# A change to a kernel

A Trainium2 kernel in raw Bass. Each change is traced through the code before it is run; then its result is given, and at the end why.

## The inputs

From the reference program:

~~~python
D_MODEL = 1024
BATCH = 1
SEQ = 512
DEPTH = 2
DEC_BATCH = 1
DEC_SEQ = 1024
PAST_LEN = 128
EPS = 1e-6
N_EVEN = (DEPTH + 1) // 2
N_ODD = DEPTH // 2
W_A = D_MODEL
S5_GROUP = 16
S5_GROUPS = W_A // S5_GROUP
S5_STATE = 64
MLA_HEADS = D_MODEL // 128
MLA_NOPE = 128
MLA_ROPE = 64
MLA_V = 128
W_B = MLA_HEADS * MLA_V
Q_LORA = (3 * D_MODEL) // 8
KV_LORA = D_MODEL // 4
ROPE_THETA = 10000.0
Q_BLOCK = 128
MLA_SCALE = (MLA_NOPE + MLA_ROPE) ** -0.5
W_C = D_MODEL
MLSTM_HEADS = 4
MLSTM_DH = W_C // MLSTM_HEADS
CONV_WIDTH = 3
CONV_PAD = CONV_WIDTH // 2
W_D = D_MODEL
GLA_HEADS = 4
GLA_DK_TOTAL = W_D // 2
GLA_DK = GLA_DK_TOTAL // GLA_HEADS
GLA_DV = W_D // GLA_HEADS
GATE_RANK = 16
GATE_TAU = 16.0
CHUNK = 64
EVEN_SPLITS = (W_A, W_A, Q_LORA, KV_LORA, MLA_ROPE, W_B)
IN_EVEN = sum(EVEN_SPLITS)
ODD_SPLITS = (W_C, W_C, W_C, W_C, 4 * MLSTM_HEADS, GLA_DK_TOTAL, GLA_DK_TOTAL, W_D, W_D, 2 * GATE_RANK)
IN_ODD = sum(ODD_SPLITS)
F32 = jnp.float32
~~~

## The kernel

This version passes the check below. Parts that the changes do not touch are left out, as marked.

~~~python
from contextlib import ExitStack
import math
import numpy as np
import concourse.bass as bass
from concourse import mybir
F32 = mybir.dt.float32
F32R = mybir.dt.float32r
ALU = mybir.AluOpType
ACT = mybir.ActivationFunctionType
AX_X = mybir.AxisListType.X
AX_XY = mybir.AxisListType.XY
P = 128
D = 1024
KT = D // P
LP, LS = 512, 1024
T = LP + LS
# ... lines 17 to 22 left out
QL, KVL, ROPE = 384, 256, 64
CW = QL + KVL + ROPE
HEADS, NOPE, VD = 8, 128, 128
MLA_SCALE = (NOPE + ROPE) ** -0.5
G5, GC, ST = 64, 16, 64
CH = 8
NCS, NCP = LS // CH, LP // CH
IN_ODD = 7216
O_U, O_V, O_O, O_Z, O_G, O_Q, O_K, O_VD, O_ZD, O_LR = 0, 1024, 2048, 3072, 4096, 4112, 4624, 5136, 6160, 7184
MH, MD = 4, 256
# ... lines 33 to 38 left out
class Stage:
# ... lines 40 to 45 left out
    def over(self):
# ... lines 47 to 57 left out
    def sb(self, name, shape, dt=F32):
        return self.ctx.enter_context(self.nc.sbuf_tensor(f"{self.tag}_{name}", shape, dt))
    def ps(self, name, shape):
        return self.ctx.enter_context(self.nc.psum_tensor(f"{self.tag}_{name}", shape, F32))
    def sem(self, name):
        self.sems.append(self.ctx.enter_context(self.nc.semaphore(f"{self.tag}_{name}")))
        return self.sems[-1]
# ... lines 65 to 75 left out
class GluStart:
    CHUNK = (1, 2, 0)
    F0 = 4
    AHEAD = 12
    def __init__(self, nc, d, outer):
# ... lines 81 to 88 left out
        self.raw_in = [outer.sem(f"raw_in{u}") for u in range(4)]
        self.first_in = [outer.sem(f"first_in{k}") for k in range(KT)]
        self.ghi_done, self.glo_done, self.whi_done, self.w_ready, self.grp_done = (
            outer.sem(x) for x in ("ghi_done", "glo_done", "whi_done", "w_ready", "grp_done"))
# ... lines 93 to 106 left out
class AttentionStart:
    KC = 5
    def __init__(self, nc, outer):
# ... lines 110 to 119 stand in the diff
            eng.wait_ge(self.y_out[k], 16 * 6 * D // W256 // 4)
def even_front(nc, d, after):
    NPAIR = G5 // 2
    Q = 2 * NPAIR
    TC = CH * GC
    NC = NCS + NCP
# ... lines 126 to 140 left out
    NG = len(order)
# ... lines 142 to 152 left out
    with Stage(nc, "ef") as s:
# ... lines 154 to 164 left out
        warm = s.sb("warm", [P, 2])
# ... lines 166 to 203 left out
        after.bank = pb
        const_in, s5_in, warm_set, warm_done = (s.sem(x) for x in ("const_in", "s5_in", "warm_set", "warm_done"))
# ... lines 206 to 222 left out
        with s.block() as block:
            @block.sync
            def _(sp):
# ... lines 226 to 260 left out
                def lag_load(b):
# ... lines 262 to 264 left out
                    for t in range(CH):
                        at = (CH - 1 - t) * GC
                        sp.dma_start(wt[t * GC:(t + 1) * GC, :, :],
                                     d["lagrow"][4 * b:4 * b + 4, :, at:at + TC].rearrange("g c n -> c g n")).then_inc(wt_in, 16)
                w_load(0)
                x_load(0)
                sp.dma_start(ident[:, :], d["ident"][:, :]).then_inc(const_in, 16)
                sp.dma_start(gcol[:, :], d["pre_col"][0]).then_inc(const_in, 16)
# ... lines 273 to 305 left out
                for k in range(KT):
                    sp.dma_start(after.wraw[:, k, :], after.w[k, :, :, 0:W256]).then_inc(after.first_in[k], 16)
# ... lines 308 to 314 left out
            def _(pool):
# ... lines 316 to 328 left out
                pool.memset(warm[:, :], 1.0).then_inc(warm_set, 1)
# ... lines 330 to 353 left out
                for k in range(KT):
                    pool.wait_ge(after.whi_done, k + 1)
                    pool.tensor_tensor(grouped(after.wlo[:, k:k + 1, :]), by_group(after.wraw[:, k:k + 1, :]),
                                       grouped(after.whi[:, k:k + 1, :]).bitcast(F32), ALU.subtract).then_inc(after.w_ready, 1)
            @block.scalar
            def _(act):
# ... lines 360 to 396 left out
                def block_diag(b):
# ... lines 398 to 400 left out
                    for h in range(2):
                        r = slice(64 * h, 64 * h + 64)
                        for x, sign in enumerate((1.0, -1.0)):
                            one = bp[r, x, 0, 0, TC - GC:TC]
                            both = bass.AP(one.tensor, one.offset, [one.ap[0], (TC + GC, 2), (TC, 2), (1, GC)])
                            act.activation(bbd[b % 2][r, x, :, :, h * GC:(h + 1) * GC], both, ACT.Copy, scale=sign).then_inc(bbd_done, 1)
# ... lines 407 to 502 left out
            def _(dve):
# ... lines 504 to 645 left out
                def turns(b):
# ... lines 647 to 649 left out
                    for dr in range(2):
                        at = slice(NCP, NC) if dr == 0 else slice(0, NCS)
# ... lines 652 to 748 left out
                for k in range(KT):
                    dve.wait_ge(after.ghi_done, k + 1)
                    tt(after.glo[:, k, :], after.raw[k % 4][:, :], after.ghi[:, k, :].bitcast(F32), ALU.subtract).then_inc(after.glo_done, 1)
            @block.tensor
            def _(pe):
# ... lines 754 to 784 left out
                def lag(b):
# ... lines 786 to 790 left out
                    for x in range(2):
                        for dr in range(2):
                            for j in range(2):
                                at = 64 * dr + 32 * j
# ... lines 795 to 813 left out
                def chunk_out(b):
# ... lines 815 to 819 left out
                    for j in range(2):
# ... lines 821 to 823 left out
                        for x in range(2):
                            for dr in range(2):
                                at = GC * (1 - dr)
# ... lines 827 to 833 left out
                pe.wait_ge(const_in, 32)
# ... lines 835 to 868 left out
                for f in range(after.F0):
                    pe.wait_ge(after.w_ready, f + 1)
                    pe.wait_ge(after.glo_done, f + 1)
                    for h in range(2):
                        after.product(pe, f, h)
def glu(nc, d, start, after):
    NW, NG, KC = D // W256, 6, 5
    TG = NW * NG
    chunk, F0 = start.CHUNK, start.F0
    order = [(0, h, c) for c in chunk for h in range(2)] + [(t, h, c) for t in range(1, NW) for h in range(2) for c in chunk]
    NORM, SQUARE = (8, 12, 18), (3, 7, 13)
    with Stage(nc, "gl") as s:
# ... lines 881 to 884 left out
        cf = [s.sb(f"cf{u}", [P, KC, 512]) for u in range(2)]
# ... lines 886 to 890 left out
        s.sb("gap", [P, 424])
# ... lines 892 to 911 left out
        def cut(c):
            return slice(c * 512, (c + 1) * 512)
        def made(t, h):
            return KT + 2 * (t - 1) + h + 1 if t else KT
        with s.block() as block:
            @block.sync
            def _(sp):
# ... lines 919 to 921 left out
                def latents(i):
                    if i >= 2:
                        sp.wait_ge(cf_out[i % 2], 16)
                    sp.dma_start(cf[i % 2][:, :, :], d["q2"][0:KC * P, cut(chunk[i])].rearrange("(k p) t -> p k t", p=P)).then_inc(cf_in[i % 2], 16)
# ... lines 926 to 943 left out
                for g in range(4, TG):
# ... lines 945 to 949 left out
                    if g - 5 in NORM:
                        i = NORM.index(g - 5)
                        sp.wait_ge(cn_done, KC * (i + 1))
                        sp.dma_start(d["q2"][0:KC * P, cut(chunk[i])].rearrange("(k p) t -> p k t", p=P), cf[i % 2][:, :, :]).then_inc(cf_out[i % 2], 16)
                        if i == 0:
                            latents(2)
                    if g == TG - 2:
                        sp.wait_ge(grp_done, 3 * NG)
                        sp.wait_ge(w_ready, made(2, 1))
                        for u, done in enumerate((after.first_in, after.second_in)):
# ... lines 960 to 966 stand in the diff
                    sp.wait_ge(cf_out[u], 32 - 16 * u)
            @block.gpsimd
# ... lines 969 to 986 left out
            def _(act):
# ... lines 988 to 1001 left out
                def square(i):
# ... lines 1003 to 1005 left out
                    act.activation(sq[:, :, :], cf[i % 2][:, :, :], ACT.Square).then_inc(sq_done, 1)
# ... lines 1007 to 1039 left out
            def _(dve):
# ... lines 1041 to 1045 left out
                def normed(i):
                    a = acc[i % 2]
                    for x, n in enumerate((QL, KVL)):
                        dve.wait_ge(ss_mm, 2 * i + x + 1)
                        dve.tensor_scalar(a[:, cut(x)], a[:, cut(x)], 1.0 / n, EPS, ALU.mult, ALU.add).then_inc(ms_done, 1)
# ... lines 1051 to 1059 left out
                def joined(g):
                    t, h, c = order[g]
                    k = 2 * t + h
                    dve.wait_ge(glo_done, (chunk.index(c) + 1) * KT)
# ... lines 1064 to 1081 left out
            def _(pe):
                def squares(i):
# ... lines 1084 to 1088 left out
                    for x, k in enumerate((0, 3)):
                        pe.matmul(acc[i % 2][:, cut(x)], ones[:, :], sq[:, k, :], start=True, stop=True).then_inc(ss_mm, 1)
# ... lines 1091 to 1122 left out
def attention(nc, d, ahead, start):
    KC = 5
    STEPS = 12 * HEADS
    chunk = (1, 2, 0)
# ... lines 1127 to 1149 left out
    opening = [("k", 0, 1), ("q", 0, 1), ("r", 0, 1), ("k", 0, 2), ("q", 0, 2), ("r", 0, 2)]
# ... lines 1151 to 1164 left out
    roped = {x: i for i, x in enumerate([x for x in opening if x[0] == "r"])}
    with Stage(nc, "at") as s:
        chi, clo = s.sb("chi", [P, KC, T], F32R), s.sb("clo", [P, KC, T], F32R)
# ... lines 1168 to 1170 left out
        assert ahead.bytes <= 4 * (2 * KC * T + 2 * KC * P + 3 * 4 * VD)
        ident = s.sb("ident", [P, P])
        st = [s.sb(f"st{u}", [P, 4]) for u in range(3)]
# ... lines 1174 to 1185 stand in the diff
            rhi, rlo = ([o_.sb(f"{x}{u}", [P, 3, P], F32R) for u in range(2)] for x in ("rhi", "rlo"))
        qrr = s.sb("qrr", [P, T])
        zb, y = ([s.sb(f"{x}{u}", [P, 256]) for u in range(3)] for x in ("zb", "y"))
        pr = [s.sb(f"pr{u}", [P, LS]) for u in range(3)]
        pth, ptl = ([s.sb(f"{x}{u}", [P, LS // P, 2, P], F32R) for u in range(2)] for x in ("pth", "ptl"))
# ... lines 1191 to 1198 stand in the diff
            s.sem(x) for x in ("hw_in", "hhi_done", "hlo_done", "vw_in", "vhi_done", "vlo_done", "rhi_done", "rlo_done"))
        rw_in = [s.sem(f"rw_in{u}") for u in range(2)]
        pj_mm, ph_done, pl_done, rope_mm, sign_set, swap_done, rope_mul, rope_done = (
            s.sem(x) for x in ("pj_mm", "ph_done", "pl_done", "rope_mm", "sign_set", "swap_done", "rope_mul", "rope_done"))
# ... lines 1203 to 1205 left out
            s.sem(x) for x in ("sc_done", "mx_done", "nm_done", "exp_done", "rs_done", "pr_done", "tr_done", "hi_done",
                               "lo_done", "o_done", "y_done"))
# ... lines 1208 to 1214 stand in the diff
            return slice(c * 512, (c + 1) * 512)
        def table(x, c):
            if c == 0:
                return rope[:, x, :].rearrange("p (t n) -> p t n", t=CH)[:, :, 0:NCP]
            return rope[:, x, (c - 1) * 512:c * 512].rearrange("p (t n) -> p t n", t=4)
        def by_position(x, c):
            return x.rearrange("p (t n) -> p t n", t=4 if c else CH)
        def target(x, hi):
# ... lines 1223 to 1225 left out
            return {"q": (qnl, qnh), "k": (knl, knh)}[kind][hi][:, cut(c)]
# ... lines 1227 to 1231 left out
        with s.block() as block:
            @block.sync
            def _(sp):
# ... lines 1235 to 1240 left out
                def value_weights(p):
# ... lines 1242 to 1244 left out
                    for j in range(2):
                        at = (2 * (2 * p + j) + 1) * P
                        sp.dma_start(vraw[:, :, j, :], wkv[:, :, at:at + P]).then_inc(vw_in, 16)
                def rope_weights(p):
# ... lines 1249 to 1258 stand in the diff
                    sp.dma_start(d["qr"][p * P:(p + 1) * P, cut(c)], r1[i % 2][:, :]).then_inc(rope_out[i % 2], 16)
                def query_rope(h):
                    if h:
                        sp.wait_ge(qr_hi, 2 * h)
                        sp.wait_ge(qr_done, 2 * h)
                    for x in range(2):
                        at = h // 2 * P + 64 * x + 32 * (h % 2)
                        for a in range(2):
                            sp.dma_start(qrr[64 * a + 32 * x:64 * a + 32 * x + 32, :], d["qr"][at:at + 32, :]).then_inc(qr_in, 16)
# ... lines 1268 to 1281 left out
                rope_weights(1)
                start.stored(sp, (2, 3))
# ... lines 1284 to 1290 stand in the diff
                rope_weights(2)
                for p in range(4):
                    for c in chunk:
                        rope_store(p, c)
                    if p == 0:
                        for u in range(2):
                            sp.wait_ge(rope_out[u], 16 * (2 - u))
                        sp.wait_ge(over, 1)
                        query_rope(0)
# ... lines 1300 to 1302 left out
                for n in range(STEPS + 6):
                    h, r = divmod(n, 12)
                    if h + 1 < HEADS and r == 2:
                        head_weights(h + 1)
                        query_rope(h + 1)
# ... lines 1308 to 1321 left out
            def _(pool):
# ... lines 1323 to 1332 left out
                def rope_low(p):
                    u = p % 2
                    pool.wait_ge(rhi_done, p + 1)
# ... lines 1336 to 1341 stand in the diff
                    pool.tensor_copy(krh[:, t], kr2[:, 0, t]).then_inc(kr_hi, 1)
                    pool.wait_ge(kr_hi, i + 1)
                    pool.tensor_tensor(krl[:, t], kr2[:, 0, t], krh[:, t].bitcast(F32), ALU.subtract).then_inc(kr_split, 1)
                def query_split(h, long):
                    t = slice(LP, T) if long else slice(0, LP)
# ... lines 1347 to 1353 left out
                head_low(0)
                start.stored(pool, (2, 3))
# ... lines 1356 to 1366 stand in the diff
                        query_split(h, False)
                    if r == 6 and h + 1 < HEADS:
                        head_low(h + 1)
                    if r == 7 and h % 2 == 1 and h + 1 < HEADS:
                        value_low((h + 1) // 2)
                    if r == 8 and h + 1 < HEADS:
                        query_split(h + 1, True)
            @block.scalar
            def _(act):
                def first_high(x, k):
                    act.wait_ge(start.first_in, 16)
                    act.activation(chi[:, k, cut(chunk[0])], cf[0][:, k, :], ACT.Copy).then_inc(chi_done, 1)
                def latent_high(i):
                    act.wait_ge(third_in if i == 2 else start.second_in, 16)
                    act.activation(chi[:, :, cut(chunk[i])], cf[i % 2][:, :, :], ACT.Copy).then_inc(chi_done, 1)
                def head_high(h):
# ... lines 1383 to 1385 left out
                    else:
                        act.wait_ge(start.head_in, 32)
                    act.activation(hhi[:, :, :], (hraw if h else start.hraw)[:, :, :], ACT.Copy).then_inc(hhi_done, 1)
                def value_high(p):
                    act.wait_ge(vw_in, 32 * (p + 1))
                    if p:
# ... lines 1392 to 1398 stand in the diff
                def rope_swap(x):
                    i = roped[x]
                    act.wait_ge(rope_mm, i + 1)
                    if i >= 2:
                        act.wait_ge(rope_done, i - 1)
                    for a in range(2):
                        of, to = slice(64 * (1 - a), 64 * (2 - a)), slice(64 * a, 64 * (a + 1))
                        act.activation(r2[i % 2][to, :], ring[slot[x] % 3][of, :], ACT.Copy, scale=sign[of, :]).then_inc(swap_done, 1)
                def project_high(x):
                    act.wait_ge(pj_mm, made[x])
                    act.wait_ge(*reader(x))
                    act.activation(target(x, True), ring[slot[x] % 3][:, :], ACT.Copy).then_inc(ph_done, 1)
                def exponent(n):
# ... lines 1412 to 1415 left out
                    act.activation(pr[u][:, 0:ln], sc[n % 2][:, 0:ln], ACT.Exp, bias=st[u][:, 1:2],
                                   scale=MLA_SCALE, accum_out=st[u][:, 2:3]).then_inc(exp_done, 1)
                def scaled(n):
                    u, ln = n % 3, tile_of(n)[2][1]
                    act.wait_ge(rs_done, n + 1)
                    act.activation(pr[u][:, 0:ln], pr[u][:, 0:ln], ACT.Copy, scale=st[u][:, 3:4]).then_inc(pr_done, 1)
# ... lines 1422 to 1431 left out
                rope_high(0)
                latent_high(1)
# ... lines 1434 to 1449 stand in the diff
                            rope_high(x[1] + 2)
# ... lines 1451 to 1460 stand in the diff
                        turned_high(n - 2, 0)
                    if 1 <= n < STEPS + 1:
                        scaled(n - 1)
                    if n >= 2 and parts(n - 2) == 2:
# ... lines 1465 to 1470 stand in the diff
                            head_high(h + 1)
                        if r == 6 and h % 2 == 1 and h + 1 < HEADS:
                            value_high((h + 1) // 2)
# ... lines 1474 to 1476 left out
            def _(dve):
                tt = dve.tensor_tensor
                def first_low(x, k):
                    t = cut(chunk[0])
                    dve.wait_ge(chi_done, x + 1)
                    tt(clo[:, k, t], cf[0][:, k, :], chi[:, k, t].bitcast(F32), ALU.subtract).then_inc(clo_done, 1)
                def latent_low(i):
# ... lines 1484 to 1497 stand in the diff
                    u = i % 2
                    if i >= 2:
                        dve.wait_ge(rope_out[u], 16 * (i // 2))
                    dve.wait_ge(swap_done, 2 * i + 2)
                    if i >= 2:
                        dve.wait_ge(rope_done, i - 1)
                    tt(by_position(r1[u][:, :], c), by_position(ring[slot[x] % 3][:, :], c), table(0, c), ALU.mult).then_inc(rope_mul, 1)
                    tt(by_position(r2[u][:, :], c), by_position(r2[u][:, :], c), table(1, c), ALU.mult).then_inc(rope_mul, 1)
                    dve.wait_ge(rope_mul, 2 * i + 2)
                    tt(r1[u][:, :], r1[u][:, :], r2[u][:, :], ALU.add).then_inc(rope_done, 1)
                def project_low(x):
                    dve.wait_ge(ph_done, made[x])
                    dve.wait_ge(*reader(x))
                    tt(target(x, False), ring[slot[x] % 3][:, :], target(x, True).bitcast(F32), ALU.subtract).then_inc(pl_done, 1)
                def peak(n):
                    b, ln = st[n % 3], tile_of(n)[2][1]
# ... lines 1514 to 1516 left out
                    dve.tensor_reduce(b[:, 0:1], sc[n % 2][:, 0:ln], AX_X, ALU.max).then_inc(mx_done, 1)
# ... lines 1518 to 1538 left out
                dve.memset(sign, 1.0).then_inc(sign_set, 1)
                dve.wait_ge(sign_set, 1)
                for a in (0, 96):
# ... lines 1542 to 1561 stand in the diff
                            dve.wait_ge(rope_out[u], 96)
                    if 1 <= n < STEPS + 1:
                        inverse(n - 1)
                    if 2 <= n < STEPS + 2:
# ... lines 1566 to 1571 stand in the diff
                        gated((n - 5) // 2)
                    if n < STEPS:
                        for x in fillers(n):
                            project_low(x)
# ... lines 1576 to 1578 left out
            def _(pe):
# ... lines 1580 to 1596 left out
                def project(x):
# ... lines 1598 to 1607 left out
                    else:
                        pe.wait_ge(hlo_done, h + 1)
                        pe.wait_ge(clo_done, 1 if kind == "k" and c == chunk[0] else chunk.index(c) + 2)
                        ks = range(3) if kind == "q" else range(3, KC)
                        mm = sums(out[:, :], [((hhi[:, k, :], hlo[:, k, :]), (chi[:, k, cut(c)], clo[:, k, cut(c)])) for k in ks])
                    mm.then_inc(pj_mm, 1)
                def rope_group(x):
                    _, p, c = x
                    pe.wait_ge(rlo_done, p + 1)
                    pe.wait_ge(clo_done, chunk.index(c) + 2)
                    free(x)
                    sums(ring[slot[x] % 3][:, :],
                         [((rhi[p % 2][:, k, :], rlo[p % 2][:, k, :]), (chi[:, k, cut(c)], clo[:, k, cut(c)])) for k in range(3)]).then_inc(rope_mm, 1)
                def scores(n, c):
                    h, t, (t0, ln) = tile_of(n)
                    r = n % 12
                    q = slice(t * P, (t + 1) * P)
                    if c == 0:
# ... lines 1626 to 1641 stand in the diff
                    pe.matmul(out, qnl[:, q], knh[:, k], start=False, stop=False)
                    pe.matmul(out, qr[:, q], krh[:, k], start=False, stop=False)
                    mm = pe.matmul(out, qr[:, q], krl[:, k], start=False, stop=True)
# ... lines 1645 to 1653 left out
                def values(m, half):
                    h, t, (t0, ln) = tile_of(2 * m)
                    nb = ln // P
                    if half == 0:
                        pe.wait_ge(lo_done, before(2 * m + 2))
                        if m % 6 == 0:
                            pe.wait_ge(pl_done, made["v", h // 2, 5])
                        elif m % 6 == 4:
# ... lines 1662 to 1674 stand in the diff
                    for g in range(2):
                        if n < STEPS and g < parts(n):
# ... lines 1677 to 1682 stand in the diff
                        for x in fillers(n):
                            project(x)
class FirstPass:
    NT1 = 3
    KO = 2 * D // P
    def __init__(self, nc, outer, tag, w_out, yt, even):
# ... lines 1689 to 1700 left out
                s.sb("gap", [P, 4 * D])
# ... lines 1702 to 1708 left out
        self.raw_in = [outer.sem(f"raw_in{u}") for u in range(3)]
        self.p_in = [outer.sem(f"p_in{u}") for u in range(4)]
        self.whi_done, self.wlo_done, self.phi_done, self.plo_done = (
            outer.sem(x) for x in ("whi_done", "wlo_done", "phi_done", "plo_done"))
        self.loaded, self.made = (2, 1) if even else (5, 2)
        if not even:
            self.y_out = [outer.sem(f"y_out{u}") for u in range(4)]
# ... lines 1716 to 1747 left out
class OddStart:
    NT0 = 4
    def __init__(self, outer):
        self.x_in = [outer.sem(f"x_in{u}") for u in range(4)]
        self.x1_done = [outer.sem(f"x1_done{u}") for u in range(2)]
        self.x1_total = [0, 0]
        (self.sq_done, self.ms_done, self.rt_done, self.rs_done, self.xn_done, self.tp_done, self.hf_done, self.hi_done,
         self.lo_done) = (outer.sem(x) for x in ("sq_done", "ms_done", "rt_done", "rs_done", "xn_done", "tp_done", "hf_done",
                                                 "hi_done", "lo_done"))
        self.w_in, self.whi_done, self.wlo_done, self.grp_done = (
            outer.sem(x) for x in ("w_in", "whi_done", "wlo_done", "grp_done"))
        self.w23_in = {k: outer.sem(f"w{k}_in") for k in (2, 3)}
class CellStart:
    G0 = 5
    CHUNK = (1, 2, 0)
    def __init__(self, nc, outer):
# ... lines 1764 to 1773 left out
            s.sb("gap", [P, 64])
            self.ahi, self.alo = (s.sb(x, [P, 2, T], F32R) for x in ("ahi", "alo"))
        self.w_in, self.wt_mm, self.wth_done, self.wtl_done, self.m_mm, self.mh_done, self.ml_done = (
            outer.sem(x) for x in ("w_in", "wt_mm", "wth_done", "wtl_done", "m_mm", "mh_done", "ml_done"))
        self.ahi_done, self.alo_done, self.grp_done, self.mb_in, self.mask_in = (
            outer.sem(x) for x in ("ahi_done", "alo_done", "grp_done", "mb_in", "mask_in"))
        self.a_in = [outer.sem(f"a_in{i}") for i in range(3)]
# ... lines 1781 to 1799 left out
def out_projection(nc, d, tag, pre, post, segments, even, odd=None):
# ... lines 1801 to 1810 left out
    with Stage(nc, tag) as s:
# ... lines 1812 to 1838 left out
        const_in = s.sem("const_in")
# ... lines 1840 to 1862 left out
        def half(m, b):
            return KO + 2 * (m - NT1) + b
        with s.block() as block:
            @block.sync
            def _(sp):
                def tile(m):
                    for b in range(2):
                        j = half(m, b)
                        if j - 3 < KO:
                            sp.wait_ge(wlo_done, j - 2)
                        else:
                            sp.wait_ge(ylo_done, j - 2 - KO)
                        sp.dma_start(raw[j % 3][:, :].rearrange("p (k t) -> p k t", k=KO // 2),
                                     yt[:, order[b * KT]:order[b * KT] + KT, m * P:(m + 1) * P]).then_inc(raw_in[j % 3], 16)
# ... lines 1877 to 1882 left out
                for i in range(pre.loaded, KO):
# ... lines 1884 to 1887 left out
                    if i == 5:
                        sp.dma_start(gain[:, :], post.partition_broadcast(P)).then_inc(const_in, 16)
# ... lines 1890 to 1993 left out
            def _(dve):
                def scale(i):
                    st = hss[i % 2]
# ... lines 1997 to 2016 left out
                for x, out, m in segs:
                    u = m % 2
                    st = ss[u]
# ... lines 2020 to 2098 left out
def odd_front(nc, d, start, cell):
# ... lines 2100 to 2110 left out
    NG = len(order)
# ... lines 2112 to 2155 left out
    with Stage(nc, "of") as s:
# ... lines 2157 to 2170 left out
        s.sb("gap", [P, 32 + 192])
# ... lines 2172 to 2174 left out
        sb_ = s.sb("sb", [P, NT, GV])
# ... lines 2176 to 2186 left out
        st = [small[:, 108 + 4 * u:112 + 4 * u] for u in range(2)]
# ... lines 2188 to 2218 left out
        const_in, mask_in = s.sem("const_in"), s.sem("mask_in")
# ... lines 2220 to 2972 left out
def mlstm(nc, d, ahead, start):
    NC, CW_ = LS // W256, W256
# ... lines 2975 to 2977 left out
    chunk, G0, NG = start.CHUNK, start.G0, 6
# ... lines 2979 to 3014 left out
    with Stage(nc, "mh") as s:
        qh, ql = (s.sb(x, [P, 2, T], F32R) for x in ("qh", "ql"))
        s.sb("mb0", [P, 2, LS])
        at = s.sb("at", [P, 2, 6, MD])
# ... lines 3019 to 3021 left out
        s.sb("gap", [P, 3 * D - 32])
# ... lines 3023 to 3028 left out
        st = small[:, 384:432].rearrange("p (a n) -> p a n", a=4)
# ... lines 3030 to 3068 left out
        def half(b):
# ... lines 3070 to 3072 left out
        with s.block() as block:
# ... lines 3074 to 3212 left out
            def _(act):
# ... lines 3214 to 3243 left out
                def exps(k):
# ... lines 3245 to 3249 left out
                    cf, cb = cs[:, h, 0, n, 0:1], cs[:, h, 0, n, 1:2]
# ... lines 3251 to 3367 left out
            def _(dve):
# ... lines 3369 to 3437 left out
                def last_scale(i):
                    dve.wait_ge(rt_done, 2 * MH + i)
                    dve.reciprocal(st[:, 3, i:i + 1], st[:, 2, i:i + 1]).then_inc(rs_done, 1)
# ... lines 3441 to 3512 left out
            def _(pe):
# ... lines 3514 to 3601 left out
                def products(g):
# ... lines 3603 to 3615 left out
                    for dr, js in ((0, range(0, i + 1)), (1, range(i, nb))):
                        out = pf[g % 2][:, dr, 0:MD + 2]
                        at_ = (i + 1) * P if dr == 0 else i * P
                        over = sample and 0 <= seg - 1 + dr < NC - 1
# ... lines 3620 to 3679 left out
def even_layer(nc, d):
# ... lines 3681 to 3685 left out
    sems["gx"].over()
    ahead = FirstPass(nc, sems["ex"], "ew", d["e_w_out"], d["yt"], True)
    attention(nc, d, ahead, attention_start)
    sems["ay"].over()
    odd_start = OddStart(sems["ox"])
    even_out_projection(nc, d, ahead, odd_start)
    sems["ex"].over()
    cell_start = CellStart(nc, sems["mx"])
    odd_front(nc, d, odd_start, cell_start)
    sems["ox"].over()
    ahead = FirstPass(nc, sems["oy"], "ow", d["o_w_out"], d["yt"], False)
    mlstm(nc, d, ahead, cell_start)
    sems["mx"].over()
# ... lines 3699 to 3714 left out
SCRATCH = {
    "u_s": (NCS, G5, CH, GC), "u_p": (NCP, G5, CH, GC),
    "za": (D, T), "zb": (D, T), "cq": (T, CW), "gt": (D, T), "yt": (2 * D, T), "x1": (T, D),
    "qn": (HEADS * NOPE, T), "qr": (HEADS * ROPE, T), "kn": (HEADS * NOPE, T), "kr": (P, T), "v": (T, HEADS * VD),
    "uc": (D, T), "tmo": (T, 5 * D), "qkd": (D, T), "at": (D, T), "lagrow": (G5, GC, 15 * GC), "cpow": (8, P, 2 * 2 * 4 * (CH + 1) * GC), "utd": (G5 // 2, P, 2 * (NCS + NCP)),
    "hst": (8, P, 2 * 2 * 4 * (NCS + NCP)), "gg": (P, T), "mrow": (8, T), "q2": (D, T), "k2": (D, T),
}
def constants():
    i = np.arange(P)
    pos = np.concatenate([np.arange(LP), np.arange(LS)]).astype(np.float32)
    inv = (np.float32(10000.0) ** (-np.arange(0, ROPE, 2, dtype=np.float32) / np.float32(ROPE))).astype(np.float32)
    ang = (pos[:, None] * inv[None, :]).astype(np.float64)
    cos, sin = np.cos(ang).astype(np.float32), np.sin(ang).astype(np.float32)
    half = np.concatenate([cos, cos], 1), np.concatenate([-sin, sin], 1)
# ... lines 3729 to 3735 stand in the diff
        "m_from": (i[:, None] >= i[None, :]).astype(np.float32),
    }
def laid_out(a):
    def columns(v):
        return v.reshape(v.shape[0], -1, P).transpose(0, 2, 1)
    def state_major(v):
        v = v[0].reshape(2, G5 // 2, 2, ST, -1)
        return v.transpose(2, 3, 0, 1, 4).reshape(P, 2, G5 // 2, -1)
    uq = a["e_w_uq"][0].reshape(QL, HEADS, NOPE + ROPE)
    rope = uq[:, :, NOPE:]
    return {
        "pre_col": columns(a["pre_norm"]),
        "qn_col": columns(a["e_q_norm"])[0], "kvn_col": columns(a["e_kv_norm"])[0],
        "lam_re": state_major(a["e_lam_re"])[..., 0], "lam_im": state_major(a["e_lam_im"])[..., 0],
        "log_dt": state_major(np.repeat(a["e_log_dt"][..., None], ST, 3))[..., 0],
# ... lines 3751 to 3757 stand in the diff
        "gate2_col": a["o_gate2_b"][0].reshape(2, GH, GK).transpose(1, 2, 0),
    }
def gate_columns(w):
    out = np.zeros((D, P), np.float32)
# ... lines 3762 to 3767 left out
def kernel(**inputs):
# ... lines 3769 to 3772 left out
    for name, shape in INPUTS.items():
        inputs[name] = arrays[name] = np.ascontiguousarray(inputs[name])
# ... lines 3775 to 3789 left out
~~~

## The check

Each version is built for the chip and then run in the instruction-level simulator with its race detector on. The run must end, and the outputs must be finite and agree with the reference within bounds. A version can fail by a data race, a semaphore race, a deadlock, NaN or inf, wrong values, a read of memory that it has not written, or a refusal by the build. The simulator fills memory that was never written with NaN and refuses most reads of bytes that still belong to an earlier tile.

## Change 1, to the kernel above

~~~diff
--- before.py
+++ after.py
@@ -110,10 +110,10 @@
         with Stage(nc, "aw") as s:
             s.sb("ahead", [P, 35 * D + 64])
             self.cf = [s.sb(f"cf{u}", [P, self.KC, 512]) for u in range(2)]
-            self.pos = s.sb("pos", [P, 2, LS])
+            self.rope = s.sb("rope", [P, 2, LS])
             self.hraw = s.sb("hraw", [P, self.KC, P])
-        self.first_in, self.second_in, self.pos_in, self.head_in = (
-            outer.sem(x) for x in ("first_in", "second_in", "pos_in", "head_in"))
+        self.first_in, self.second_in, self.rope_in, self.head_in = (
+            outer.sem(x) for x in ("first_in", "second_in", "rope_in", "head_in"))
         self.y_out = [outer.sem(f"y_out{k}") for k in range(4)]
     def stored(self, eng, ks):
         for k in ks:
@@ -960,7 +960,7 @@
                             sp.wait_ge(cf_out[u], 16)
                             sp.dma_start(after.cf[u][:, :, :], d["q2"][0:KC * P, cut(chunk[u])].rearrange("(k p) t -> p k t", p=P)).then_inc(done, 16)
                         for x in range(2):
-                            sp.dma_start(after.pos[:, x, :], d["rope_fm"][x][:, LP:T]).then_inc(after.pos_in, 16)
+                            sp.dma_start(after.rope[:, x, :], d["rope_fm"][x]).then_inc(after.rope_in, 16)
                         sp.dma_start(after.hraw[:, 0:3, :], d["w_uq_nope"][:, 0:P].rearrange("(k p) n -> p k n", p=P)).then_inc(after.head_in, 16)
                         sp.dma_start(after.hraw[:, 3:5, :], d["e_w_ukv"][:, 0:P].rearrange("(k p) n -> p k n", p=P)).then_inc(after.head_in, 16)
                 for u in range(2):
@@ -1174,12 +1174,13 @@
         qnh, qnl, qr, knh, knl, krh, krl = (s.sb(x, [P, T], F32R) for x in ("qnh", "qnl", "qr", "knh", "knl", "krh", "krl"))
         vh, vl = (s.sb(x, [P, NT, 2, VD], F32R) for x in ("vh", "vl"))
         hraw = s.sb("hraw", [P, KC, P])
-        s.sb("gap", [P, 40])
-        cf, pos, pos_in = start.cf, start.pos, start.pos_in
+        warm = s.sb("warm", [P, 1])
+        s.sb("gap", [P, 32])
+        cf, rope, rope_in = start.cf, start.rope, start.rope_in
         with Stage(nc, "ap") as o_:
             o_.sb("latents", [P, 2, KC, 512])
+            o_.sb("tables", [P, 2, LS])
             kr2 = o_.sb("kr2", [P, 2, T])
-            rope = o_.sb("rope", [P, 2, LS])
             r1 = [o_.sb(f"r1{u}", [P, 512]) for u in range(2)]
             o_.sb("r2", [P, 2 * 512])
             rraw = [o_.sb(f"rraw{u}", [P, 3, P]) for u in range(2)]
@@ -1191,8 +1192,8 @@
         sc = [s.ps(f"sc{u}", [P, LS]) for u in range(2)]
         ring = [s.ps(f"ring{u}", [P, 512]) for u in range(3)]
         o = s.ps("o", [P, 512])
-        r2 = [o[:, :], sc[1][:, 512:1024]]
-        const_in, third_in, rope_set, over = (s.sem(x) for x in ("const_in", "third_in", "rope_set", "over"))
+        r2 = [sc[1][:, 512:1024], o[:, :]]
+        const_in, third_in, over = (s.sem(x) for x in ("const_in", "third_in", "over"))
         kr_in, kr_mul, kr_done, kr_hi, kr_split = (s.sem(x) for x in ("kr_in", "kr_mul", "kr_done", "kr_hi", "kr_split"))
         chi_done, clo_done = s.sem("chi_done"), s.sem("clo_done")
         hw_in, hhi_done, hlo_done, vw_in, vhi_done, vlo_done, rhi_done, rlo_done = (
@@ -1208,7 +1209,7 @@
         z_in = [s.sem(f"z_in{u}") for u in range(3)]
         y_out = [s.sem(f"y_out{u}") for u in range(3)]
         wn = d["w_uq_nope"].rearrange("(k p) n -> p k n", p=P)
-        wr = d["w_uq_rope"].rearrange("(k p) (q a x i) -> q x a p k i", p=P, a=2, x=2, i=32)
+        wr = d["w_uq_rope"].rearrange("(k p) (q n) -> q p k n", p=P, n=P)
         sign = st[0][:, 0:1]
         wkv = d["e_w_ukv"].rearrange("(k p) n -> p k n", p=P)
         def cut(c):
@@ -1249,10 +1250,7 @@
                     if p >= 2:
                         sp.wait_ge(rhi_done, p - 1)
                         sp.wait_ge(rlo_done, p - 1)
-                    for x in range(2):
-                        for a in range(2):
-                            at = 64 * x + 32 * a
-                            sp.dma_start(rraw[p % 2][:, :, at:at + 32], wr[p, x, a]).then_inc(rw_in[p % 2], 16)
+                    sp.dma_start(rraw[p % 2][:, :, :], wr[p]).then_inc(rw_in[p % 2], 16)
                 def rope_store(p, c):
                     i = roped["r", p, c]
                     sp.wait_ge(rope_done, i + 1)
@@ -1284,7 +1282,6 @@
                 sp.dma_start(ident[:, :], d["ident"][:, :]).then_inc(const_in, 16)
                 sp.wait_ge(clo_done, 2)
                 sp.dma_start(cf[0][:, :, :], d["q2"][0:KC * P, cut(chunk[2])].rearrange("(k p) t -> p k t", p=P)).then_inc(third_in, 16)
-                sp.wait_ge(rope_set, 2)
                 sp.wait_ge(hlo_done, 1)
                 for a in range(2):
                     sp.dma_start(kr2[64 * a:64 * a + 64, :, :], d["q2"][KC * P:(KC + 1) * P, :].rearrange("(x p) t -> p x t", x=2)).then_inc(kr_in, 16)
@@ -1336,6 +1333,15 @@
                     if p >= 2:
                         pool.wait_ge(rope_mm, 3 * (p - 1))
                     pool.tensor_tensor(rlo[u][:, :, :], rraw[u][:, :, :], rhi[u][:, :, :].bitcast(F32), ALU.subtract).then_inc(rlo_done, 1)
+                def key_rope(i):
+                    c = chunk[i]
+                    t = cut(c)
+                    pool.wait_ge(rope_in, 32)
+                    pool.wait_ge(kr_in, 32)
+                    for x in range(2):
+                        pool.tensor_tensor(by_position(kr2[:, x, t], c), by_position(kr2[:, x, t], c), table(x, c), ALU.mult).then_inc(kr_mul, 1)
+                    pool.wait_ge(kr_mul, 2 * (i + 1))
+                    pool.tensor_tensor(kr2[:, 0, t], kr2[:, 0, t], kr2[:, 1, t], ALU.add).then_inc(kr_done, 1)
                 def key_split(i):
                     t = cut(chunk[i])
                     pool.wait_ge(kr_done, i + 1)
@@ -1356,11 +1362,15 @@
                 rope_low(0)
                 value_low(0)
                 rope_low(1)
-                for i in range(3):
-                    key_split(i)
+                key_rope(0)
+                key_split(0)
+                key_rope(1)
                 rope_low(2)
+                key_split(1)
                 query_split(0, True)
                 rope_low(3)
+                key_rope(2)
+                key_split(2)
                 for n in range(STEPS):
                     h, r = divmod(n, 12)
                     if r == 0:
@@ -1392,7 +1402,7 @@
                         act.wait_ge(pj_mm, made["v", p - 1, 1])
                     act.activation(whv[:, :, :, :], vraw[:, :, :, :], ACT.Copy).then_inc(vhi_done, 1)
                 def rope_high(p):
-                    act.wait_ge(rw_in[p % 2], 64 * (p // 2 + 1))
+                    act.wait_ge(rw_in[p % 2], 16 * (p // 2 + 1))
                     if p >= 2:
                         act.wait_ge(rope_mm, 3 * (p - 1))
                     act.activation(rhi[p % 2][:, :, :], rraw[p % 2][:, :, :], ACT.Copy).then_inc(rhi_done, 1)
@@ -1434,16 +1444,14 @@
                 start.stored(act, (2, 3))
                 for x in opening[0:2]:
                     project_high(x)
-                act.wait_ge(pos_in, 32)
-                for x in range(2):
-                    act.activation(rope[:, x, :].rearrange("p (t n) -> p n t", t=CH), pos[:, x, :].rearrange("p (n t) -> p n t", t=CH), ACT.Copy
-                                   ).then_inc(rope_set, 1)
-                value_high(0)
                 act.wait_ge(sign_set, 3)
                 rope_swap(opening[2])
+                value_high(0)
+                for x in opening[3:5]:
+                    project_high(x)
                 rope_high(1)
                 latent_high(2)
-                for x in opening[3:]:
+                for x in opening[5:-1]:
                     if x[0] == "r":
                         rope_swap(x)
                         if x[1] in (0, 1) and x[2] == 0:
@@ -1451,10 +1459,12 @@
                     else:
                         project_high(x)
                 act.wait_ge(over, 1)
+                act.activation(warm[:, :], sign, ACT.Exp)
                 for n in range(STEPS + 2):
                     h, r = divmod(n, 12)
                     if n == 2:
                         act.wait_ge(over, 2)
+                        act.wait_ge(kr_split, 3)
                         for u in range(2):
                             act.wait_ge(rope_out[u], 96)
                     if n >= 2:
@@ -1465,6 +1475,8 @@
                         turned_high(n - 2, 1)
                     if n < STEPS:
                         exponent(n)
+                        if n == 0:
+                            rope_swap(opening[-1])
                         for x in fillers(n):
                             project_high(x)
                         if r == 5 and h + 1 < HEADS:
@@ -1484,14 +1496,6 @@
                     t = cut(chunk[i])
                     dve.wait_ge(chi_done, i + 2)
                     tt(clo[:, :, t], cf[i % 2][:, :, :], chi[:, :, t].bitcast(F32), ALU.subtract).then_inc(clo_done, 1)
-                def key_rope(i):
-                    c = chunk[i]
-                    t = cut(c)
-                    dve.wait_ge(kr_in, 32)
-                    for x in range(2):
-                        tt(by_position(kr2[:, x, t], c), by_position(kr2[:, x, t], c), table(x, c), ALU.mult).then_inc(kr_mul, 1)
-                    dve.wait_ge(kr_mul, 2 * (i + 1))
-                    tt(kr2[:, 0, t], kr2[:, 0, t], kr2[:, 1, t], ALU.add).then_inc(kr_done, 1)
                 def query_rope(x):
                     _, p, c = x
                     i = roped[x]
@@ -1542,20 +1546,14 @@
                     dve.memset(sign[a:a + 32, :], -1.0).then_inc(sign_set, 1)
                 for x in opening[0:2]:
                     project_low(x)
-                dve.wait_ge(rope_set, 2)
+                dve.wait_ge(rope_in, 32)
                 query_rope(opening[2])
+                for x in opening[3:5]:
+                    project_low(x)
                 latent_low(2)
                 dve.sem_inc(over, 1)
-                for x in opening[3:]:
-                    if x[0] == "r":
-                        query_rope(x)
-                        if x[1] == 0:
-                            for i in ((0,) if x[2] else (1, 2)):
-                                key_rope(i)
-                    else:
-                        project_low(x)
-                dve.wait_ge(rope_done, 12)
-                dve.sem_inc(over, 1)
+                for x in opening[5:-1]:
+                    (query_rope if x[0] == "r" else project_low)(x)
                 for n in range(STEPS + 6):
                     if n == 2:
                         for u in range(2):
@@ -1566,6 +1564,10 @@
                         turned_low(n - 2, 0)
                     if n < STEPS:
                         peak(n)
+                    if n == 0:
+                        query_rope(opening[-1])
+                        dve.wait_ge(rope_done, 12)
+                        dve.sem_inc(over, 1)
                     if 2 <= n < STEPS + 2 and parts(n - 2) == 2:
                         turned_low(n - 2, 1)
                     if n >= 5 and n % 2 == 1 and (n - 5) // 2 < STEPS // 2:
@@ -1626,16 +1628,17 @@
                         if r == 0:
                             pe.wait_ge(pl_done, made["q", h, 1] if h else made["q", 0, 2])
                             pe.wait_ge(qr_done, 2 * h + 1)
-                            pe.wait_ge(kr_split, 3)
+                            pe.wait_ge(kr_split, 2)
                         elif r == 4:
                             pe.wait_ge(pl_done, made["q", h, 2])
                         elif r == 8:
                             pe.wait_ge(pl_done, made["k", h, 0])
                             pe.wait_ge(qr_done, 2 * h + 2)
+                            pe.wait_ge(kr_split, 3)
                         if n >= 2:
                             pe.wait_ge(exp_done, n - 1)
                     elif n == 1:
-                        pe.wait_ge(rope_done, 12)
+                        pe.wait_ge(rope_done, 11)
                     out, k = sc[n % 2][:, cut(c)], slice(t0 + c * 512, t0 + (c + 1) * 512)
                     pe.matmul(out, qnh[:, q], knh[:, k], start=True, stop=False)
                     pe.matmul(out, qnh[:, q], knl[:, k], start=False, stop=False)
@@ -1662,13 +1665,15 @@
                             pe.wait_ge(pl_done, made["v", h // 2, 1])
                         if m:
                             pe.wait_ge(y_done, m)
+                        else:
+                            pe.wait_ge(rope_done, 12)
                     for c in range(half * nb // 2, (half + 1) * nb // 2):
                         for k, (a, b) in enumerate(((vh, pth), (vh, ptl), (vl, pth))):
                             mm = pe.matmul(o[:, 0:256], a[:, t0 // P + c, h % 2, :], b[m % 2][:, c, :, :].rearrange("p a q -> p (a q)"),
                                            start=(c == 0 and k == 0), stop=(c == nb - 1 and k == 2))
                     if half:
                         mm.then_inc(o_done, 1)
-                for x in opening:
+                for x in opening[:-1]:
                     (rope_group if x[0] == "r" else project)(x)
                 pe.wait_ge(const_in, 16)
                 for n in range(STEPS + 6):
@@ -1677,6 +1682,8 @@
                             scores(n, g)
                         if 2 <= n < STEPS + 2 and g < parts(n - 2):
                             turn(n - 2, g)
+                    if n == 0:
+                        rope_group(opening[-1])
                     if n >= 4 and (n - 4) // 2 < STEPS // 2:
                         values((n - 4) // 2, n % 2)
                     if n < STEPS:
@@ -3729,7 +3736,7 @@
     return {
         "ident": np.eye(P, dtype=np.float32),
         "rope_tm": np.concatenate(half, 1),
-        "rope_fm": np.stack([np.tile(h.T, (2, 1)) for h in half]),
+        "rope_fm": np.stack([np.tile(h[LP:].reshape(LS // CH, CH, ROPE).transpose(2, 1, 0).reshape(ROPE, LS), (2, 1)) for h in half]),
         "upto": np.where(i[:, None] <= i[None, :], 0.0, 1e30).astype(np.float32),
         "downto": np.where(i[:, None] >= i[None, :], 0.0, 1e30).astype(np.float32),
         "m_upto": (i[:, None] <= i[None, :]).astype(np.float32),
@@ -3751,7 +3758,7 @@
         "b_re": state_major(a["e_b_re"]), "b_im": state_major(a["e_b_im"]),
         "c_re": state_major(a["e_c_re"].transpose(0, 1, 2, 4, 3)), "c_im": state_major(a["e_c_im"].transpose(0, 1, 2, 4, 3)),
         "d_skip": a["e_d_skip"].reshape(G5, GC).T,
-        "w_uq_nope": uq[:, :, :NOPE].reshape(QL, -1), "w_uq_rope": rope.reshape(QL, -1),
+        "w_uq_nope": uq[:, :, :NOPE].reshape(QL, -1), "w_uq_rope": rope.reshape(QL, HEADS // 2, 2, 2, ROPE // 2).transpose(0, 1, 3, 2, 4).reshape(QL, -1),
         "w_uq_swap": np.concatenate([rope[:, :, ROPE // 2:], rope[:, :, :ROPE // 2]], 2).reshape(QL, -1),
         "conv_col": columns(np.concatenate([a["o_conv_w"][0], a["o_conv_b"]])).transpose(1, 2, 0),
         "gate_w": gate_columns(a["o_w_in"][0]), "gate_b": a["o_gate_b"][0].reshape(2, 2, MH).transpose(0, 2, 1),
~~~

### Trace

1. The diff, hunk by hunk.
 - AttentionStart: `pos` becomes `rope`, same shape [P, 2, LS]; `pos_in` becomes `rope_in`.
 - glu: two loads of `d["rope_fm"][x]` into `after.rope`.
 - attention, SBUF: `warm` [P, 1] added, gap 40 to 32; `tables` placed before `kr2`, the old `rope` tile gone.
 - PSUM: the halves of `r2` swap, and `rope_set` goes.
 - `wr` and `rope_weights`: one DMA in place of four, `rw_in` 64 to 16.
 - sync: the `rope_set` wait before the `kr2` load goes.
 - Pool takes `key_rope` from Vector.
 - Scalar: reorder, a `warm` Exp, the last `rope_swap` moved into n = 0, and a `kr_split` wait at n = 2.
 - Vector: last `query_rope` and second `over` moved into n = 0.
 - PE: thresholds `kr_split` 2/3, `rope_done` 11/12; last `rope_group` moved into n = 0.
 - Host: `rope_fm` and `w_uq_rope` relaid.

2. Does `start.rope` sit on `tables`? The stage "aw" begins with 35*1024+64 = 35904 floats, then two `cf` (5120), `rope` (2048) and `hraw` (640). In "ap", `latents` is 5120 and `tables` 2048, so the offsets agree provided `warm` plus the gap keeps the old 40 floats. That holds if a [P, 1] tile occupies 32 bytes (8 + 32). The printed sizes support it: chi/clo 15360, ident 128, three st at 8, seven T tiles 10752, vh/vl 6144, hraw 640, 40, and the assertion's 2*KC*P + 3*4*VD = 2816 add up to exactly 35904. The layout lines up.

3. `kr2` now covers relative floats 7168..10240 and overlaps only `start.hraw` at 7168..7808. Is its load ordered behind the readers of `hraw`? `sp.wait_ge(hlo_done, 1)` remains, and the low half is made from the high half, so both reads are over. The removed `rope_set` wait protected `pos`, which `kr2` no longer covers.

4. Table contents. `h[LP:]` reshaped (128, 8, 64) and transposed (2, 1, 0) gives (64, 8, 128), that is, t-major. `table` splits (t n) with t = 8 for c = 0 and keeps n below NCP = 64, which is positions 0..511; for c = 1, 2 it takes four t's each. The layout matches. The declaration of `INPUTS` shapes is left out.

5. Rope weights. The host transposes (q, a, x, i) into (q, x, a, i), so the columns of each pair run 64x + 32a + i, what the four old DMAs built. Loads p = 0, 1, 2, 3 give `rw_in[p%2]` the values 16, 16, 32, 32, against `16 * (p // 2 + 1)`. The counts agree.

6. Pool `key_rope`. Operands are SBUF only. `rope_in` 32 is two DMAs and `kr_in` 32 is two. After i = 0, 1, 2 `kr_mul` is 2, 4, 6, each waited before the add; `key_split` waits `kr_done` i + 1. Steps r = 0..7 of head 0 use keys 512..1535, chunks 1 and 2, hence `kr_split` 2; the short tiles at r = 8 wait for 3. This is consistent.

7. PSUM. Now i even uses `sc[1][:, 512:1024]` and i = 11 uses `o`. In `scores` the `elif n == 1` belongs to `if c == 0`, so the upper half of `sc[1]` waits `rope_done` 11, which covers i = 10. `values` at m = 0 waits `rope_done` 12 before writing `o`. Score 0 uses `sc[0]`. There is no bank conflict.

8. SBUF reuse by the second set of tiles. `pr[0]` and `pr[1]` lie at 3072..5120, in `latents`; `pr[2]` at 5120..6144 falls on `tables`, and `pth[0]` at 6144..8192 on `tables` and `kr2`. Scalar waits `over` 2 and `kr_split` 3 at n = 2 before these writes. `over` reaches 2 after `dve.wait_ge(rope_done, 12)`, so Vector's table readers are finished, and `kr_split` 3 covers those of Pool's `key_rope`.

9. Order at n = 0. PE: scores, `rope_group(opening[-1])`, fillers. Scalar: `exponent(0)`, `rope_swap(opening[-1])`, fillers. Vector: `peak(0)`, `query_rope(opening[-1])`, fillers. The ring order is the same on each, and score 0 does not need the last rope group, so no cycle shows here.

10. What do the moved swap and the new Exp read? `sign = st[0][:, 0:1]` is unchanged, and both use it: `act.activation(warm[:, :], sign, ACT.Exp)` and `scale=sign[of, :]`. `peak(n)` has `b = st[n % 3]` and writes `b[:, 0:1]`. At n = 0 that is `st[0][:, 0:1]`, the same four bytes per partition. Before the change all twelve swaps were closed by `rope_done` 12 before `peak(0)`.

11. Is the Exp's read ordered before `peak(0)`'s write? The Exp carries no `then_inc`. Scalar's increments ahead of it end with those of `opening[5:-1]`, for instance `swap_done` 22 for i = 10, on which Vector waits in `query_rope`; these say nothing of the later Exp. Scalar's first increment after it is `exp_done` of `exponent(0)`, which has bias `st[0][:, 1:2]` derived from the maximum, so it follows `peak(0)`. The two lines of `peak` that are left out could therefore wait on no Scalar increment that proves the Exp finished. PE's route (`pl_done`, `qr_done`, `kr_split` 2, then `sc_done`) also passes through no Scalar event after the Exp. The Trainium skill's architecture page states that the engines run in parallel and synchronise only through semaphores. The read and the write are unordered.

12. The moved swap. `rope_swap(opening[-1])` stands after `exponent(0)` on Scalar, and `exponent(0)` depends on the negated maximum. So `st[0][:, 0:1]` holds row maxima of score 0 by then, not the -1/+1 of the `sign` memsets. The twelfth rope group has its swapped half scaled by score maxima: finite but wrong queries for that group. This access is ordered, so it is a value fault.

13. Weighing. The layout, counts, banks and reuse close. Two faults share one cause, `sign` living in column 0 of `st[0]`. The unordered Exp read against `peak(0)` exists on every schedule and is met at the opening of the step loop, before any output is compared; the wrong scale appears only in the result. The forecast is a data race on `st[0][:, 0:1]`, with wrong values as the alternative if the Exp's read goes unreported.

Verdict before the run: it fails with a data race (chance of passing: 4 in 100).

### Result

The version failed with a data race.

~~~text
RaceCondition: Single-core race (core 0)
WRITE(at_st0) without proper synchronization with prior op READ(at_st0) which is Activation instruction #608, but this WRITE is only synchronized with Activation instructions through #607.
Prior Instruction I-9286 : ACT Activation wait:S[at_over]>=1 out=[dt.float32@at_warm_set:[[1, 128], [1, 1]]] in=[dt.float32@at_st0_set:[[4, 128], [1, 1]], 0, 1, 0] func=ActivationFunctionType.Exp 
Current Instruction I-10586 : DVE TensorReduce wait:S[at_sc_done]>=1 out=[dt.float32@at_st0_set:[[4, 128], [1, 1]]] in=[dt.float32@at_sc0_set:[[1024, 128], [1, 1024]]] op=AluOpType.max axis=AxisListType.X  update:S[at_mx_done]++1
~~~

## Trying a fix

Steps 10 to 12 found it: the READ(at_st0) is `act.activation(warm[:, :], sign, ACT.Exp)`, Activation #608; the WRITE is `peak(0)`'s `tensor_reduce`, synchronized only through #607. A wait would leave `rope_swap(opening[-1])` scaling by maxima, so `sign` needs bytes that no step writes.

~~~diff
--- before.py
+++ after.py
@@ -1171,5 +1171,5 @@
         assert ahead.bytes <= 4 * (2 * KC * T + 2 * KC * P + 3 * 4 * VD)
         ident = s.sb("ident", [P, P])
-        st = [s.sb(f"st{u}", [P, 4]) for u in range(3)]
+        st = [s.sb(f"st{u}", [P, 8]) for u in range(3)]
         qnh, qnl, qr, knh, knl, krh, krl = (s.sb(x, [P, T], F32R) for x in ("qnh", "qnl", "qr", "knh", "knl", "krh", "krl"))
         vh, vl = (s.sb(x, [P, NT, 2, VD], F32R) for x in ("vh", "vl"))
@@ -1211,5 +1211,5 @@
         wn = d["w_uq_nope"].rearrange("(k p) n -> p k n", p=P)
         wr = d["w_uq_rope"].rearrange("(k p) (q n) -> q p k n", p=P, n=P)
-        sign = st[0][:, 0:1]
+        sign = st[0][:, 4:5]
         wkv = d["e_w_ukv"].rearrange("(k p) n -> p k n", p=P)
         def cut(c):
~~~

Column 4 is written only by the `sign` memsets, so both the Exp and the last swap read -1 and +1, unordered with nothing. Step 2 counts each `st` tile as 8 floats already, so [P, 8] should move no later tile. The risk is a left-out line that takes a whole `st` tile, or a second fault in the moved work at n = 0, whose counts and reuse held in the trace. Chance of passing: 87 in 100.

The patched version passed the check.

The run confirms that `sign` in column 4 ends the reported race and that the build takes `st` at [P, 8]; the patched version was not run on a chip. The patch cures the fault and, by step 12's reading, the swap's wrong scale, which no run showed alone. No wait is added and nothing of the change is given up.

## Why change 1 failed

The rule is in the message: a write needs an order after every earlier read of the same bytes. The Trainium skill's architecture page agrees that engines synchronise only through semaphores. In the kernel before the change the only printed Scalar readers of `sign` were the rope swaps, all closed by `dve.wait_ge(rope_done, 12)` before the step loop. A chip has the same unordered pair, but the Exp feeds nothing printed and `peak(0)` waits on PE work, so whether this race by itself harms the result is not settled.

The trace in hindsight. Steps 10 and 11 decided it. Step 2 is loose in one place: "That holds if a [P, 1] tile occupies 32 bytes" leaves the allocation assumed; the patched version keeps `warm` at [P, 1] with the gap of 32 and passes, which fits that rounding but does not prove it. Step 11 rested on left-out lines of `peak`, and it miscounts them: it says two lines, but the marker before the `tensor_reduce` covers three, 1514 to 1516. Step 12, the wrong scale in the twelfth rope group, names a second fault that the code bears out and that the first run stopped before; the patched version does not have it, since `peak` leaves column 4 alone. Step 4 left the `INPUTS` shapes open; the patched version's pass settles that they fit. Step 8 says that Scalar's waits at n = 2 come before all the writes it lists; that is false of `pr[0]` and `pr[1]`, which `exponent(0)` and `exponent(1)` write earlier, behind `over` 1. That is enough for them, since they lie in `cf[1]` of `latents`, which Vector reads last in `latent_low(1)`, and before it raises `over` Vector waits for `rope_mul` 2 in `query_rope(opening[2])`, which comes after `latent_low(1)`.

To carry over. When a view such as `sign` borrows a column of a working tile, list every read that a change adds or moves past the point where the tile's own writer starts, and find the increment that tells that writer each read is over; where a read is ordered after the writer instead, check that the bytes still hold the value it needs.
